# Transformer stack: differential, neighbourhood and grouped attention, LRU, convolution, gated FFN

A Trainium2 kernel in raw Bass, and a series of changes to it. Each change is traced through the code, then its result is given.

The kernel runs a fixed sequence of stages, each a projection, attention, convolution or feed-forward step on activations held in `XT`, with scratch tiles placed at fixed offsets of one shared SBUF region. SP issues the printed weight loads and the loads of `nab`, the PE multiplies tiles split into high and low parts, and the Scalar and Vector engines split weights, empty PSUM and do most of the elementwise work. GpSimd takes powers for the norms, sums squares and masks the neighbourhood bias in `nab`. Every engine has its own program, and named semaphores such as `ot_sq`, `lru_at`, `na_bias` and `h_ready` order them. On the Vector engine, `link` makes a dependent instruction wait for the one before it.

## The inputs

The reference program's inputs, by name, type and shape:

~~~text
x: float32 [1, 256, 1024]
c: float32 [1, 1024]
ada_w: float32 [2, 1024, 3072]
ada_b: float32 [2, 3072]
norm_g: float32 [2, 1024]
final_g: float32 [1024]
t5_table: float32 [4, 32]
even_w_in: float32 [1, 1024, 3072]
even_w_out: float32 [1, 1024, 1024]
da_lam: float32 [1, 4, 64]
da_subln_g: float32 [1, 128]
lru_conv_w: float32 [1, 4, 512]
lru_conv_b: float32 [1, 512]
lru_w_a: float32 [1, 2, 8, 64, 64]
lru_b_a: float32 [1, 2, 512]
lru_w_x: float32 [1, 2, 8, 64, 64]
lru_b_x: float32 [1, 2, 512]
lru_lambda: float32 [1, 2, 512]
odd_w_in: float32 [1, 1024, 4096]
odd_w_out: float32 [1, 1024, 1024]
na_rpb: float32 [1, 16, 15, 31]
c_2: float32 [1, 1024]
ctx_2: float32 [1, 256, 1024]
c_ctx_2: float32 [1024]
mod_w_2: float32 [2, 1024, 9216]
mod_b_2: float32 [2, 9216]
norm_g_2: float32 [2, 3, 1024]
ffn_w13_2: float32 [2, 2, 1024, 5632]
ffn_w2_2: float32 [2, 2, 2816, 1024]
conv_w_in_2: float32 [1, 1024, 3072]
conv_k_2: float32 [1, 3, 1024]
conv_w_out_2: float32 [1, 1024, 1024]
attn_w_qkv_2: float32 [1, 1024, 1536]
attn_q_g_2: float32 [1, 128]
attn_k_g_2: float32 [1, 128]
attn_w_o_2: float32 [1, 1024, 1024]
mlstm_w_in_2: float32 [0, 1024, 3088]
mlstm_b_gate_2: float32 [0, 4, 4]
mlstm_norm_g_2: float32 [0, 1024]
mlstm_w_o_2: float32 [0, 1024, 1024]
~~~

## The kernel

This version passes the check below. Parts that the changes do not touch are left out, as marked.

~~~python
import math
from contextlib import ExitStack
import numpy as np
import concourse.bass as bass
from concourse import mybir
P = 128
D = 1024
KC = D // P
LAT = 256
TOK = 512
QB = LAT // P
FFN = 2816
FC = FFN // P
W2H = FC // 2
HD = 64
EPS = 1e-6
HEAD_SCALE = HD ** -0.5
GQA_SCALE = P ** -0.5
LAM_INIT = 0.8 - 0.6 * math.exp(0.0)
MASKED = -1e30
RPB_R, RPB_C = 15, 31
RAW = 2
SPLIT = 2
GRAW = 4
PER = 4
LEAD = 2
LEADG = 2
_WIDTHS = dict(ada_b=48, norm_g=2 * KC, final_g=KC, mod_b=288, norm_g2=2 * 3 * KC * 2, subln_g=1,
# ... lines 29 to 33 left out
NVEC = _at
STAGES = [
# ... lines 36 to 53 left out
ADA_TILES = 24
FIRST = 2 * KC
# ... lines 56 to 76 left out
def build(nc, A):
    f32, f32r = mybir.dt.float32, mybir.dt.float32r
    ALU, ACT, AX = mybir.AluOpType, mybir.ActivationFunctionType, mybir.AxisListType
    S, ORDER, NTILES, NG = make_stages()
    def stage_of(n):
        return next(s for s in ORDER if s.n0 <= n < s.n0 + s.tiles)
    ctx = ExitStack()
    with ctx:
        def sem(name):
            return ctx.enter_context(nc.semaphore(name))
# ... lines 87 to 92 left out
        XT = sb("XT", [P, KC, TOK])
# ... lines 94 to 115 left out
        def view(name, at, shape, dt=f32):
            n = int(np.prod(shape[1:])) * 4
            assert at + n <= shared_bytes, name
            return nc.alloc_sbuf_tensor_at(name, shape, dt, offset=shared + at)
        KB = 1024
# ... lines 121 to 130 left out
        evtok = view("evtok", 44 * KB, [P, QB, 512])
        xc = view("xc", 48 * KB, [P, 4, LAT])
        gates = view("gates", 52 * KB, [P, 2, 8, LAT])
        aT = view("aT", 68 * KB, [P, 8, LAT])
        tT = view("tT", 76 * KB, [P, 8, LAT])
        OT = view("OT", 84 * KB, [P, 4, LAT])
        dP = view("dP", 30 * KB, [P, 2, QB, LAT])
        od = view("od_proj", 0, [P, 32, LAT])
        nab = view("nab", 32 * KB, [P, 16, 6 * HD])
        natok = view("natok", 56 * KB, [P, QB, D])
        nag = view("nag", 64 * KB, [P, KC, LAT])
        naP = view("naP", 72 * KB, [P, 2, 2, QB, LAT])
        cv = view("cv_proj", 0, [P, 24, TOK])
        cy = view("cy", 48 * KB, [P, 2, TOK])
        gqk = view("gqk", 0, [P, KC * LAT + 2 * TOK])
        gv = view("gv", 12 * KB, [P, 2, TOK])
        gsq = view("gsq", 16 * KB, [P, KC * LAT + 2 * TOK])
        rope = view("rope", 40 * KB, [P, 2 * 512 + P])
        gtok = view("gtok", 46 * KB, [P, 4, 256])
        gP = view("gP", 50 * KB, [P, 2, 4, LAT])
        grot = view("grot", 58 * KB, [P, 2, 512])
        acc = [[ctx.enter_context(nc.psum_tensor(f"acc{a}{b}", [P, 512], f32)) for b in range(2)] for a in range(2)]
        psGT = ctx.enter_context(nc.psum_tensor("psGT", [P, 1024], f32))
        psG = psGT[:, 0:512]
        psN = ctx.enter_context(nc.psum_tensor("psN", [P, 512], f32))
        psT = [psGT[:, 512:1024], ctx.enter_context(nc.psum_tensor("psT1", [P, 512], f32))]
# ... lines 157 to 181 left out
        def V(name, i=0, n=1):
            return vec[:, COL[name] + i:COL[name] + i + n]
        def at(t, i):
            if isinstance(i, int):
                return t[:, i, :]
            return t[:, bass.ds(i, 1), :].rearrange("p a n -> p (a n)")
# ... lines 188 to 197 left out
        def raw_slot(s, u, ahead):
            return (s.n0 + u + ahead) % RAW
        def raw_loads(s, u, i, ahead):
            return i * (16 * PER // RAW) + 16 * ((s.n0 + u + ahead) // RAW + 1)
        def g_bank(c):
            return acc[c // 2][c % 2] if c < 4 else (psN if c == 4 else psG)
        block = ctx.enter_context(nc.Block())
        NORMS = {n: i for i, n in enumerate(["even_in", "odd_in", "ffn0_up", "conv_in", "ffn1_up", "ffn2_up", "gqa_q", "ffn3_up"])}
        SUMMED = {"even_in": 6, "odd_in": 5, "ffn0_up": 5, "conv_in": 6, "ffn1_up": 5, "ffn2_up": 6, "gqa_q": 6, "ffn3_up": 5}
        SUM0 = {n: sum(SUMMED[m] for m in NORMS if NORMS[m] < NORMS[n]) for n in NORMS}
        SQ_TOK = {n: LAT if n in ("even_in", "ffn3_up") else TOK for n in NORMS}
        H_ORDER = ["even_in", "even_out", "odd_in", "odd_out", "ffn0_up", "conv_in", "conv_out", "ffn1_up", "ffn2_up",
# ... lines 210 to 232 left out
        NORM_TOK = {"even_in": LAT, "odd_in": LAT, "ffn0_up": TOK, "conv_in": TOK, "ffn1_up": TOK,
                    "ffn2_up": TOK, "gqa_q": TOK, "ffn3_up": LAT}
        X_FROM = {"odd_in": "even_out", "ffn0_up": "odd_out", "conv_in": "ffn0_down", "ffn1_up": "conv_out",
                  "ffn2_up": "ffn1_down", "gqa_q": "ffn2_down", "ffn3_up": "gqa_out"}
        X_TO = {f: n for n, f in X_FROM.items()}
        def summed_of(s):
            return X_TO.get(s.name)
        SPLIT_EARLY = {S[n].n0 + 1 for n in NORMS}
        class Att:
            def __init__(a, name, groups, maps, keys, q, k, v, probs, bias, scale, feeds):
                a.name, a.groups, a.maps, a.keys, a.kb = name, groups, maps, keys, keys // P
                a.q, a.k, a.v, a.probs, a.bias, a.scale, a.feeds = q, k, v, probs, bias, scale, feeds
# ... lines 245 to 257 left out
                 .rearrange("p (i k) -> p i k", k=HD)[:, :, ::-1], HEAD_SCALE, "odd_out")
        gqa = Att("gqa", KC, 1, TOK, lambda g, m, qb: gqk[:, g * LAT + qb * P:g * LAT + (qb + 1) * P],
                  lambda g, m: gqk[:, KC * LAT + (g // 4) * TOK:KC * LAT + (g // 4 + 1) * TOK],
                  lambda g, m, kb: gtok[:, kb, (g // 4) * P:(g // 4 + 1) * P], lambda b, m, kb: gP[:, b, kb, :],
                  None, GQA_SCALE, "gqa_out")
        L = tmp[:, 0:2, :].rearrange("p b (m k) -> p b m k", m=2)
        PR = tmp[:, 2:4, :]
        lru_xc, lru_gate, lru_at, lru_m2, lru_mult, lru_hs, ev_th, ev_thx = (
            sem(x) for x in ("lru_xc", "lru_gate", "lru_at", "lru_m2", "lru_mult", "lru_hs", "ev_th", "ev_thx"))
        ev_gps, sp_ready, sp_exp, lam_sum, lam_exp = sem("ev_gps"), sem("sp_ready"), sem("sp_exp"), sem("lam_sum"), sem("lam_exp")
        ot_sq, ot_ss, ot_mean, ot_rstd = sem("ot_sq"), sem("ot_ss"), sem("ot_mean"), sem("ot_rstd")
        t5_ps, t5_cp, t5_st = sem("t5_ps"), sem("t5_cp"), sem("t5_st")
        na_bias, na_th, na_sg = sem("na_bias"), sem("na_th"), sem("na_sg")
        g_sq, g_ss, g_mean, g_rstd, g_n, g_rps, g_rot = (sem(x) for x in ("g_sq", "g_ss", "g_mean", "g_rstd", "g_n", "g_rps", "g_rot"))
        cv_center, cv_y, cv_out, cv_hi = sem("cv_center"), sem("cv_y"), sem("cv_out"), sem("cv_hi")
        @block.sync
        def _(sp):
            def load(n, s=None, t=None, u=None):
                if s is None:
                    s = stage_of(n)
                    t, u, slot, w = n - s.n0, None, n % RAW, n - RAW + 1
                else:
                    slot, w = raw_slot(s, u, LEAD), s.n0 + t + LEAD - RAW + 1
                    t = t + LEAD
                if not isinstance(w, int) or w > 0:
# ... lines 283 to 290 left out
            def load_first(i):
                sp.dma_start(afirst[i][:, :, :], A["ada_w"][2 * i:2 * i + 2, :, :].rearrange("n p k -> p n k")).then_inc(a_loaded[i], 16)
            sp.dma_start(cfirst[:, :], A["c"].partition_broadcast(P)).then_inc(ld_c, 16)
            load_first(0)
            sp.dma_start(vec[:, :], A["vec"]).then_inc(ld_vec, 16)
            sp.dma_start(ident[:, :], A["ident"]).then_inc(ld_ident, 16)
            load_first(1)
            sp.dma_start(XT[:, :, 0:LAT], A["x_t"]).then_inc(ld_x, 16)
# ... lines 299 to 315 left out
            def load_bias(r, i):
                src = bass.AP(tensor=A["na_rpb"].tensor, offset=(5 - r + i) * RPB_C + RPB_C // 2 - (HD - 1),
                              ap=[[1, HD], [RPB_R * RPB_C, 16], [1, HD]])
                sp.dma_start(nab[r * HD:(r + 1) * HD, :, i * HD:(i + 1) * HD], src).then_inc(ld_nab, 16)
            for si, s in enumerate(ORDER):
                if s.name == "gqa_q":
                    sp.wait_ge(drained["dve"], S["ffn2_down"].drained1)
                    sp.dma_start(rope[:, :], A["rope"]).then_inc(ld_rope, 16)
                def step(t, u, i, s=s):
                    n = s.n0 + t
                    if isinstance(t, int):
# ... lines 327 to 339 left out
                    if s.name == "odd_in" and isinstance(t, int) and t < 8:
                        if t == 0:
                            sp.wait_ge(g_done, 2 * ADA_TILES)
                            sp.wait_ge(h_ready, H0["even_out"] + KC)
                        for j in ((2 * t, 2 * t + 1) if t < 4 else (t + 4,)):
                            load_bias(*divmod(j, 6))
# ... lines 346 to 350 left out
        def _(pool):
            nc.gpsimd.memset(expo[:, 0:24], -0.5).then_inc(expo_set, 1)
            pool.wait_ge(expo_set, 1)
            def power(out, x, n):
                return nc.gpsimd.tensor_tensor(out, x, expo[:, 0:n], ALU.pow)
            def norm(name):
                i, n = NORMS[name], SQ_TOK[name]
                for k in range(1, SUMMED[name] + 1):
                    pool.wait_ge(n_sq, KC * i + k + 1)
                    if k > 1:
                        pool.wait_ge(n_sum, SUM0[name] + k - 1)
                    nc.gpsimd.tensor_tensor(tmp[:, 2, 0:n], tmp[:, 0 if k == 1 else 2, 0:n], tmp[:, k % 2, 0:n], ALU.add).then_inc(n_sum, 1)
                pool.wait_ge(n_mean, i + 1)
                if name == "odd_in":
                    power(rctx[:, :], means[:, 2:4], 2).then_inc(n_pow, 1)
                if name == "ffn0_up":
                    power(rstd[:, 0:4], means[:, 0:4], 4).then_inc(n_pow, 1)
                    pool.wait_ge(n_pow, 2)
                    nc.gpsimd.tensor_tensor(rstd[:, 4:6], rstd[:, 0:2], rstd[:, 2:4], ALU.mult).then_inc(n_rstd, 1)
                else:
                    power(rstd[:, 0:NORM_TOK[name] // P], means[:, 0:NORM_TOK[name] // P], NORM_TOK[name] // P).then_inc(n_rstd, 1)
            norm("even_in")
            pool.wait_ge(ot_mean, 1)
            power(rstd[:, 0:8], means[:, 0:8], 8).then_inc(ot_rstd, 1)
            norm("odd_in")
            pool.wait_ge(ld_nab, 12 * 16)
            nb = nab[:, :, :].rearrange("p h (i k) -> p (h i) k", k=HD)
            for r in range(2):
                p = slice(r * HD, (r + 1) * HD)
                for k, (base, ch, step, lo, hi) in enumerate((
                        (8 + HD - 1, -1, -1, 16, HD),
                        (7 - HD + 1, 1, 1, 0, 48))):
                    part = nb[p, :, lo:hi]
                    ins = nc.gpsimd.affine_select(out=part, in_=part, compare_op=ALU.is_ge, fill=MASKED,
                                                  base=base + step * lo, pattern=[[0, 96], [step, hi - lo]],
                                                  channel_multiplier=ch)
                    ins.then_inc(na_bias, 1)
                    pool.wait_ge(na_bias, 2 * r + k + 1)
            norm("ffn0_up")
            norm("conv_in")
            pool.wait_ge(drained["act"], S["conv_in"].drained1)
            for k in range(KC):
                nc.gpsimd.tensor_tensor(cv[:, 16 + k, :], cv[:, 8 + k, :], cv[:, 16 + k, :], ALU.mult).then_inc(cv_center, 1)
            norm("ffn1_up")
            norm("ffn2_up")
            norm("gqa_q")
            pool.wait_ge(g_mean, 1)
            power(rstd[:, 0:24], means[:, 0:24], 24).then_inc(g_rstd, 1)
            norm("ffn3_up")
        @block.scalar
        def _(act):
            chain = [0]
            def link(ins):
                chain[0] += 1
                ins.then_inc(ach, 1)
                act.wait_ge(ach, chain[0])
            def split(n, s=None, t=None, u=None, i=None, early=False):
                if s is None:
                    if n >= NTILES or (n in SPLIT_EARLY and not early):
# ... lines 410 to 417 left out
                f = s.blocks * P
                nc.scalar.activation(Wh[:, half, 0:f], raw[:, slot, 0:f], ACT.Copy).then_inc(hi_ready, 1)
            def next_split(s, t, u, i):
                if isinstance(t, int):
                    split(s.n0 + t + 1)
                else:
                    split(None, s, t, u, i)
            def project(s, dst, beside=None):
                def step(t, u, i):
                    next_split(s, t, u, i)
                    if beside:
                        beside(t)
                    act.wait_ge(tile_done, s.n0 + t + 1)
                    for j in range(2):
                        ins = nc.scalar.activation(dst(t * 2 + j), acc[u % 2][j][:, 0:s.tokens], ACT.Copy)
                    ins.then_inc(drained["act"], 1)
                tiles(act, s, PER, 1, step, head=s.tiles if beside else 1)
            def square(name, k):
# ... lines 436 to 438 left out
                if k >= 2:
                    act.wait_ge(n_sum, SUM0[name] + max(k - 2, 1))
                if name == "ffn0_up":
                    nc.scalar.activation(tmp[:, k % 2, 0:LAT], XT[:, k, 0:LAT], ACT.Square)
# ... lines 443 to 446 left out
            def splits(s):
                name = summed_of(s)
                for t in range(s.tiles):
                    next_split(s, t, t % PER, t // PER)
                    if name is None or t == 0:
                        continue
                    if s.tiles < KC:
                        act.wait_ge(drained["dve"], s.drained0 + t)
                        for k in range(2 * t - 2, 2 * t):
                            square(name, k)
                    elif t % 2 == 0:
                        act.wait_ge(drained["dve"], s.drained0 + t)
                        square(name, t // 2 - 1)
                if name is not None:
                    act.wait_ge(drained["dve"], s.drained1)
                    for k in range(KC - 2 if s.tiles < KC else KC - 1, KC):
                        square(name, k)
            def norm(name, squares=None):
                i, n = NORMS[name], NORM_TOK[name]
                split(S[name].n0 + 1, early=True)
                for k in range(KC):
                    act.wait_ge(n_t, KC * i + k + 1)
                    for h in range(n // LAT):
                        c = slice(h * LAT, (h + 1) * LAT)
                        ins = nc.scalar.activation(Hh[:, k, c], tmp[:, k % 2, c], ACT.Identity, bias=affine(name, k, h)[1])
                    ins.then_inc(n_hi, 1)
            def ffn_up(s):
                def step(t, u, i):
                    next_split(s, t, u, i)
                    act.wait_ge(tile_done, s.n0 + t + 1)
# ... lines 477 to 479 left out
                    act.wait_ge(ffn_hf, s.ffn0 + t + 1)
                    nc.scalar.activation(at3(hidh, t, s.tokens), tmp[:, 3, 0:s.tokens], ACT.Copy).then_inc(ffn_hi, 1)
                tiles(act, s, PER, 1, step, head=1)
            def at3(x, t, n):
# ... lines 484 to 486 left out
            def exps(a, u):
                act.wait_ge(a.maxed, u + 1)
                if u >= 2:
                    act.wait_ge(a.turned, u - 1)
                for m in range(a.maps):
                    src = L[:, u % 2, m, :] if a.bias else acc[u % 2][0][:, 0:a.keys]
                    ins = nc.scalar.activation(PR[:, u % 2, m * a.keys:(m + 1) * a.keys], src, ACT.Exp,
                                               bias=nmx[:, u * a.maps + m:u * a.maps + m + 1],
                                               scale=1.0 if a.bias else a.scale,
                                               accum_out=sums[:, u * a.maps + m:u * a.maps + m + 1])
                ins.then_inc(a.exped, 1)
            def copies(a, u):
                g, qb = divmod(u, QB)
                act.wait_ge(a.turned, u + 1)
                if g >= 2:
                    act.wait_ge(a.mixed, g - 1)
                nt = 1 if a is diff else a.maps
                for m in range(nt):
                    dst = a.probs(g % 2, m, slice(0, a.kb))[:, :, qb * P:(qb + 1) * P]
                    src = psT[u % 2][:, m * a.kb * P:(m + 1) * a.kb * P].rearrange("p (a n) -> p a n", n=P)
                    ins = nc.scalar.activation(dst, src, ACT.Copy)
                ins.then_inc(a.copied, 1)
            def attention(a, beside=None):
                exps(a, 0)
                for u in range(a.units):
                    if u + 1 < a.units:
                        exps(a, u + 1)
                    if beside:
                        beside(u)
                    copies(a, u)
            act.wait_ge(drained["dve"], 1)
            nc.scalar.activation(small[:, 0:1], ones[:, 0:1], ACT.Tanh)
            act.wait_ge(ld_c, 16)
            nc.scalar.activation(ctanh[:, 0, :], cfirst[:, :], ACT.Tanh, scale=0.5).then_inc(c_tanh, 1)
            act.wait_ge(ld_x, 16)
            for k in range(KC):
                square("even_in", k)
            split(0)
            norm("even_in")
            def beside_even_in(t):
                if t == 3:
                    act.wait_ge(ld_cb, 32)
                    nc.scalar.activation(ctanh[:, 1:3, :], cb[:, :, :], ACT.Tanh, scale=0.5).then_inc(c_tanh, 1)
                if t == 5:
                    act.wait_ge(sp_ready, 1)
                    nc.scalar.activation(lsc[:, 8:16], lsc[:, 0:8], ACT.Exp, scale=-1.0).then_inc(sp_exp, 1)
            project(S["even_in"], lambda m: at(ev, m), beside_even_in)
            act.wait_ge(lam_sum, 1)
            nc.scalar.activation(lam[:, 2:4], lam[:, 0:2], ACT.Exp).then_inc(lam_exp, 1)
            act.wait_ge(t5_ps, 1)
            nc.scalar.activation(t5in[0:4, 516:516 + 511], psN[0:4, 0:511], ACT.Copy).then_inc(t5_cp, 1)
            act.wait_ge(t5_cp, 1)
            act.dma_start(A["t5_rows"], t5in[0:4, 516:516 + 511]).then_inc(t5_st, 16)
            act.wait_ge(t5_st, 16)
            src = bass.AP(tensor=A["t5_rows"].tensor, offset=0, ap=[[1, P], [511, 4], [1, LAT + P]])
            act.dma_start(t5b[:, :, :], src).then_inc(ld_t5, 16)
            for kb in range(QB):
                act.wait_ge(diff.vturned, kb + 1)
                nc.scalar.activation(evtok[:, kb, :], psT[kb][:, :], ACT.Copy).then_inc(diff.vcopied, 1)
            for i in range(16):
                act.wait_ge(lru_gate, i // 2 * 2 + 2)
                nc.scalar.activation(gates[:, i // 8, i % 8, :], acc[(i // 4) % 2][(i // 2) % 2][:, (i % 2) * LAT:(i % 2 + 1) * LAT],
                                     ACT.Tanh, scale=0.5, bias=lsc[:, 16 + i:17 + i]).then_inc(ev_thx, 1)
            act.wait_ge(ev_thx, 16)
            def decay(i):
                nc.scalar.activation(aT[:, i, :], gates[:, 0, i, :], ACT.Exp, scale=lsc[:, 32 + i:33 + i], bias=lsc[:, 32 + i:33 + i])
                nc.scalar.activation(tT[:, i, :], gates[:, 0, i, :], ACT.Tanh, scale=sp4[:, i:i + 1], bias=sp4[:, i:i + 1]).then_inc(lru_at, 1)
            attention(diff, decay)
            act.wait_ge(diff.taken, 4)
            nc.scalar.activation(tmp[:, 0:2, :].rearrange("p a n -> p (a n)"), OT[:, :, :].rearrange("p a n -> p (a n)"),
                                 ACT.Square).then_inc(ot_sq, 1)
            sga = tmp[:, 2:4, :].rearrange("p a (b n) -> p (a b) n", n=LAT)
            nc.scalar.activation(sga, ev[:, 12:16, :], ACT.Tanh, scale=0.5).then_inc(ev_th, 1)
            act.wait_ge(lru_m2, 1)
            nc.scalar.activation(tT[:, :, :], tT[:, :, :], ACT.Sqrt).then_inc(lru_mult, 1)
            act.wait_ge(lru_hs, 1)
            nc.scalar.activation(aT[:, 0:4, :], ev[:, 20:24, :], ACT.Tanh, scale=0.5).then_inc(ev_th, 1)
            splits(S["even_out"])
            norm("odd_in")
            project(S["odd_in"], lambda m: at(od, m))
            act.wait_ge(drained["act"], S["odd_in"].drained1)
            nc.scalar.activation(nag[:, :, :], od[:, 24:32, :], ACT.Tanh, scale=0.5).then_inc(na_th, 1)
            for i in range(4):
                kb, hf = divmod(i, 2)
                act.wait_ge(na.vturned, i + 1)
                nc.scalar.activation(natok[:, kb, hf * 512:(hf + 1) * 512], psT[i % 2][:, :], ACT.Copy).then_inc(na.vcopied, 1)
            attention(na)
            splits(S["odd_out"])
            norm("ffn0_up")
            ffn_up(S["ffn0_up"])
            splits(S["ffn0_down"])
            norm("conv_in")
            project(S["conv_in"], lambda m: at(cv, m))
            for k in range(KC + 1):
                if k < KC:
                    act.wait_ge(cv_center, k + 1)
                    if k >= 2:
                        act.wait_ge(h_ready, H0["conv_out"] + k - 1)
                    nc.scalar.activation(cy[:, k % 2, :], cv[:, 16 + k, :], ACT.Copy, scale=V("conv_k", 3 * k + 1)).then_inc(cv_y, 1)
                if k >= 1:
                    act.wait_ge(cv_out, k)
                    nc.scalar.activation(Hh[:, k - 1, :], cy[:, (k - 1) % 2, :], ACT.Copy).then_inc(cv_hi, 1)
            splits(S["conv_out"])
            norm("ffn1_up")
# ... lines 591 to 615 left out
        def _(dve):
            chain = [0]
            def link(ins):
                chain[0] += 1
                ins.then_inc(dch, 1)
                dve.wait_ge(dch, chain[0])
            def stt(out, a, s, b, op0, op1):
                return nc.vector.scalar_tensor_tensor(out=out, in0=a, scalar=s, in1=b, op0=op0, op1=op1)
            def split(n, s=None, t=None, u=None, i=None, early=False):
                if s is None:
                    if n >= NTILES or (n in SPLIT_EARLY and not early):
# ... lines 627 to 640 left out
            def take_modulation(g, n, u, first):
# ... lines 642 to 649 left out
                else:
                    dst, bias = at_[:, bass.ds(c, n)], vec[:, bass.ds(c + b, n)]
                nc.vector.tensor_tensor(dst, gres[u % 2][:, 0:n], bias, ALU.add).then_inc(g_taken, 1)
            def dot(g, slot, loads, u, q, first):
                dve.wait_ge(g_loaded[slot], loads)
# ... lines 655 to 665 left out
            def modulation_of(s, t, u, i):
                if s.gemv:
# ... lines 668 to 672 left out
                    take_modulation(g, s.gemv, u, first)
            def splits(s, beside=None):
                def step(t, u, i):
                    next_split(s, t, u, i)
                    if beside:
                        beside(t)
                    modulation_of(s, t, u, i)
                tiles(dve, s, PER, 1, step, head=s.tiles if beside else 1)
            def norm(name, meanwhile=None):
                i, n = NORMS[name], NORM_TOK[name]
                dve.wait_ge(n_ss, i + 1)
                if name == "ffn0_up":
                    link(nc.vector.tensor_scalar(means[:, 0:2], psN[:, 0:2], 1.0 / D, EPS, ALU.mult, ALU.add))
                    link(nc.vector.reciprocal(means[:, 4:6], means[:, 0:2]))
                    link(stt(means[:, 2:4], psN[:, 2:4], 1.0 / D, means[:, 4:6], ALU.mult, ALU.mult))
                    nc.vector.tensor_scalar(means[:, 2:4], means[:, 2:4], EPS, None, ALU.add).then_inc(n_mean, 1)
                else:
                    b = SQ_TOK[name] // P
                    nc.vector.tensor_scalar(means[:, 0:b], psN[:, 0:b], 1.0 / D, EPS, ALU.mult, ALU.add).then_inc(n_mean, 1)
                if meanwhile:
                    meanwhile()
                split(S[name].n0 + 1, early=True)
                dve.wait_ge(n_spread, i + 1)
                def scaled(k):
                    for h in range(n // LAT):
                        c = slice(h * LAT, (h + 1) * LAT)
                        ins = stt(tmp[:, k % 2, c], XT[:, k, c], affine(name, k, h)[0], psN[:, c], ALU.mult, ALU.mult)
                    ins.then_inc(n_t, 1)
                base = KC * i
                scaled(0)
                for k in range(KC):
                    if k + 1 < KC:
                        if k > 0:
                            dve.wait_ge(h_ready, H0[name] + k)
                        scaled(k + 1)
                    dve.wait_ge(n_hi, base + k + 1)
                    for h in range(n // LAT):
                        c = slice(h * LAT, (h + 1) * LAT)
                        ins = stt(Hl[:, k, c], tmp[:, k % 2, c], affine(name, k, h)[1], Hh[:, k, c].bitcast(f32), ALU.add, ALU.subtract)
                    ins.then_inc(h_ready, 1)
                if name == "ffn0_up":
                    for k in range(KC):
                        stt(XT[:, k, 0:LAT], XT[:, k, 0:LAT], V("final_g", k), psT[1][:, 0:LAT], ALU.mult, ALU.mult)
            def residual(s):
                def step(t, u, i):
                    next_split(s, t, u, i)
                    modulation_of(s, t, u, i)
                    dve.wait_ge(tile_done, s.n0 + t + 1)
                    for j in range(2):
                        for h in range(s.tokens // LAT):
                            c = slice(h * LAT, (h + 1) * LAT)
                            ins = stt(XT[:, 2 * t + j, c], acc[u % 2][j][:, c], gate(s.name, 2 * t + j, h), XT[:, 2 * t + j, c],
                                      ALU.mult, ALU.add)
                    ins.then_inc(drained["dve"], 1)
                for t in range(s.tiles):
                    step(t, t % 4, t // 4)
# ... lines 729 to 793 left out
            def two_parts(k, value, width=LAT):
                link(nc.vector.tensor_copy(Hh[:, k, 0:width], value))
                nc.vector.tensor_tensor(Hl[:, k, 0:width], value, Hh[:, k, 0:width].bitcast(f32), ALU.subtract).then_inc(h_ready, 1)
            def take(a, g):
                dve.wait_ge(a.mixed, g + 1)
# ... lines 799 to 801 left out
                elif a is na:
                    v = od[:, 24 + g, :]
                    link(stt(v, o, 0.5, v, ALU.mult, ALU.mult))
                    link(nc.vector.tensor_copy(Hh[:, g, 0:LAT], v))
                    nc.vector.tensor_tensor(Hl[:, g, 0:LAT], v, Hh[:, g, 0:LAT].bitcast(f32), ALU.subtract).then_inc(h_ready, 1)
                else:
                    link(nc.vector.tensor_copy(Hh[:, g, 0:LAT], o))
                    nc.vector.tensor_tensor(Hl[:, g, 0:LAT], o, Hh[:, g, 0:LAT].bitcast(f32), ALU.subtract).then_inc(h_ready, 1)
            def attention(a):
                maxes(a, 0)
                for u in range(a.units):
                    if u + 1 < a.units:
                        maxes(a, u + 1)
                    normalise(a, u)
                    if u >= 2 and u % 2 == 0:
                        take(a, u // 2 - 1)
                take(a, a.groups - 1)
# ... lines 819 to 827 left out
            def mod_scale(l, sub):
                dve.wait_ge(g_taken, takes((2 + l * 3 + sub) * ADA_TILES + 2 * KC - 1))
                sc = mod[:, l, (sub * 3 + 1) * KC:(sub * 3 + 2) * KC, :].rearrange("p m b -> p (m b)")
                link(stt(sc, sc, 1.0, V("norm_g2", (l * 3 + sub) * 2 * KC, 2 * KC), ALU.add, ALU.mult))
# ... lines 832 to 853 left out
            def final_scale():
                link(nc.vector.tensor_tensor(fgs[:, :], mod[:, 0, KC:2 * KC, 0], V("final_g", 0, KC), ALU.mult))
            def softplus_argument():
                lv = V("lru_lambda", 0, 8)
                link(nc.vector.tensor_scalar(lsc[:, 40:48], lv, -1.0, None, ALU.mult))
                nc.vector.tensor_tensor(lsc[:, 0:8], lv, lsc[:, 40:48], ALU.max).then_inc(sp_ready, 1)
            def softplus():
                dve.wait_ge(sp_exp, 1)
# ... lines 862 to 896 left out
                x, y = ev[:, 16 + c, :], xc[:, c, :]
                link(nc.vector.tensor_scalar(y, x, V("conv_w", c * 4 + 2), V("conv_b", c), ALU.mult, ALU.add))
                link(stt(y[:, 2:], x[:, :LAT - 2], V("conv_w", c * 4 + 0), y[:, 2:], ALU.mult, ALU.add))
                link(stt(y[:, 1:], x[:, :LAT - 1], V("conv_w", c * 4 + 1), y[:, 1:], ALU.mult, ALU.add))
                stt(y[:, :LAT - 1], x[:, 1:], V("conv_w", c * 4 + 3), y[:, :LAT - 1], ALU.mult, ALU.add).then_inc(lru_xc, 1)
            dve.wait_ge(ld_t5, 16)
            attention(diff)
            dve.wait_ge(lru_xc, 4)
            dve.wait_ge(ev_thx, 16)
            for r in range(2):
                gx = gates[:, 1, 4 * r:4 * r + 4, :]
                link(stt(gx, gx, 1.0, xc[:, :, :], ALU.add, ALU.mult))
            dve.wait_ge(lru_at, 8)
            d_ = gates[:, 0, :, :]
            link(nc.vector.tensor_tensor(d_, aT[:, :, :], aT[:, :, :], ALU.mult))
            link(stt(tT[:, :, :], d_, 1.0, tT[:, :, :], ALU.add, ALU.mult))
            nc.vector.tensor_scalar(tT[:, :, :], tT[:, :, :], 1e-30, None, ALU.max).then_inc(lru_m2, 1)
            dve.wait_ge(ot_ss, 1)
            nc.vector.tensor_scalar(means[:, 0:8], psN[:, 0:8], 1.0 / P, EPS, ALU.mult, ALU.add).then_inc(ot_mean, 1)
            dve.wait_ge(ev_th, 1)
            sga = tmp[:, 2:4, :].rearrange("p a (b n) -> p (a b) n", n=LAT)
            link(stt(sga, sga, 1.0, ev[:, 12:16, :], ALU.add, ALU.mult))
            dve.wait_ge(ot_spread, 1)
            for j in range(2):
                o2 = OT[:, 2 * j:2 * j + 2, :].rearrange("p a n -> p (a n)")
                link(stt(o2, o2, lam[:, 5:6], acc[0][j][:, :], ALU.mult, ALU.mult))
            link(stt(OT[:, :, :], OT[:, :, :], 0.5, sga, ALU.mult, ALU.mult))
            for c in range(4):
                two_parts(c, OT[:, c, :])
            dve.wait_ge(lru_mult, 1)
            u_ = gates[:, 1, :, :]
            link(stt(u_, u_, 0.5, tT[:, :, :], ALU.mult, ALU.mult))
# ... lines 929 to 933 left out
            link(ins)
            nc.vector.tensor_tensor(gates[:, 1, 0:4, :], gates[:, 0, 0:4, :], gates[:, 0, 4:8, :], ALU.add).then_inc(lru_hs, 1)
            dve.wait_ge(ev_th, 2)
            link(stt(aT[:, 0:4, :], aT[:, 0:4, :], 1.0, ev[:, 20:24, :], ALU.add, ALU.mult))
            link(stt(gates[:, 1, 0:4, :], gates[:, 1, 0:4, :], 0.5, aT[:, 0:4, :], ALU.mult, ALU.mult))
            for c in range(4):
                two_parts(4 + c, gates[:, 1, c, :])
            residual(S["even_out"])
            norm("odd_in")
            splits(S["odd_in"])
            dve.wait_ge(drained["act"], S["odd_in"].drained1)
            dve.wait_ge(na_th, 1)
            link(stt(od[:, 24:32, :], nag[:, :, :], 1.0, od[:, 24:32, :], ALU.add, ALU.mult))
            dve.wait_ge(na_bias, 4)
            attention(na)
            residual(S["odd_out"])
            norm("ffn0_up", lambda: (mod_scale(0, 0), final_scale()))
            ffn_up(S["ffn0_up"])
            mod_gate(0, 0)
            ffn_down(S["ffn0_down"])
            norm("conv_in", lambda: mod_scale(0, 1))
            splits(S["conv_in"])
            dve.wait_ge(drained["act"], S["conv_in"].drained1)
            def rest(k):
                dve.wait_ge(cv_hi, k + 1)
                nc.vector.tensor_tensor(Hl[:, k, :], cy[:, k % 2, :], Hh[:, k, :].bitcast(f32), ALU.subtract).then_inc(h_ready, 1)
            for k in range(KC):
                dve.wait_ge(cv_y, k + 1)
# ... lines 962 to 989 left out
            for c in range(5):
                def part(x):
                    return x[:, c * 512:(c + 1) * 512] if c < 4 else \
                        x[:, KC * LAT:KC * LAT + 2 * TOK].rearrange("p (h n) -> p h n", h=2)[:, :, 0:LAT]
# ... lines 994 to 1010 left out
        def _(pe):
            def mm(out, lhsT, rhs, start, stop):
                return nc.tensor.matmul(out, lhsT, rhs, start=start, stop=stop)
            def three(out, half, blk, xh, xl, first, last):
# ... lines 1015 to 1018 left out
                return mm(out, wl, xh, False, last)
            def linear(s, together=False):
                if together:
                    pe.wait_ge(h_ready, H0[s.name] + KC)
                c = slice(s.t0, s.t0 + s.tokens)
                def step(t, u, i):
                    n = s.n0 + t
                    pe.wait_ge(lo_ready, n + 1)
                    if not isinstance(t, int) or s.drained0 + t > 1:
                        pe.wait_ge(drained[s.by], s.drained0 + t - 1)
                    for k in range(KC):
                        if u == 0 and not together:
                            pe.wait_ge(h_ready, H0[s.name] + k + 1)
                        for j in range(2):
                            last = three(acc[u % 2][j][:, 0:s.tokens], u % 2, j * KC + k, Hh[:, k, c], Hl[:, k, c], k == 0, k == KC - 1)
                    last.then_inc(tile_done, 1)
                tiles(pe, s, SPLIT, 0, step, head=1 if s.drained0 == 0 else 0)
                if s.name in ("even_in", "odd_in"):
                    pe.wait_ge(g_taken, s.round0 + s.tiles)
            def ffn_down(s):
                up = S[s.name.replace("down", "up")]
                c = slice(0, s.tokens)
                def step(t, u, i):
                    pe.wait_ge(lo_ready, s.n0 + t + 1)
                    if isinstance(t, int) and t < 2:
# ... lines 1044 to 1065 left out
            def norm(name):
                i = NORMS[name]
                if SUMMED[name] < KC - 2 or name == "even_in":
                    sum_of_sums(name)
                for k in range(SUMMED[name] + 1, KC):
                    pe.wait_ge(n_sq, KC * i + k + 1)
                    ins = sum_of(name, tmp[:, k % 2, :], False, k == KC - 1)
                ins.then_inc(n_ss, 1)
                pe.wait_ge(n_rstd, i + 1)
                if name == "ffn0_up":
                    pe.wait_ge(n_pow, 1)
                    for b in range(QB):
                        spread(psT[1][:, b * P:(b + 1) * P], rstd, b)
                        spread(psN[:, b * P:(b + 1) * P], rstd, 4 + b)
                        ins = spread(psN[:, LAT + b * P:LAT + (b + 1) * P], rctx, b)
                else:
                    for b in range(NORM_TOK[name] // P):
                        ins = spread(psN[:, b * P:(b + 1) * P], rstd, b)
                ins.then_inc(n_spread, 1)
            def scores(a, u):
                g, qb = divmod(u, QB)
                if u >= 2:
                    pe.wait_ge(a.maxed if a.bias else a.exped, u - 1)
                for m in range(a.maps):
                    ins = mm(acc[u % 2][m][:, 0:a.keys], a.q(g, m, qb), a.k(g, m), True, True)
                ins.then_inc(a.scored, 1)
            def turn(a, u):
                pe.wait_ge(a.normed, u + 1)
                if u >= 2:
                    pe.wait_ge(a.copied, u - 1)
                n = (1 if a is diff else a.maps) * a.kb
                for i in range(n):
                    ins = nc.tensor.transpose(psT[u % 2][:, i * P:(i + 1) * P], PR[:, u % 2, i * P:(i + 1) * P], ident[:, :])
                ins.then_inc(a.turned, 1)
            def mix(a, g):
                pe.wait_ge(a.copied, QB * (g + 1))
                if g >= 1:
                    pe.wait_ge(a.taken if a is diff else h_ready, (0 if a is diff else H0[a.feeds]) + g)
                o = psN[:, 0:LAT]
                for m in range(1 if a is diff else a.maps):
# ... lines 1106 to 1108 left out
                ins.then_inc(a.mixed, 1)
            def attention(a):
                scores(a, 0)
                scores(a, 1)
                for u in range(a.units):
                    if u + 2 < a.units:
                        scores(a, u + 2)
                    if u >= 2 and u % 2 == 0:
                        mix(a, u // 2 - 1)
                    turn(a, u)
                mix(a, a.groups - 1)
# ... lines 1120 to 1123 left out
            pe.wait_ge(ld_even, 48)
            mm(psN[0:4, 0:511], t5in[0:32, 512:516], t5in[0:32, 0:511], True, True).then_inc(t5_ps, 1)
            pe.wait_ge(drained["act"], S["even_in"].drained1)
            for kb in range(QB):
                for c in range(4):
                    ins = nc.tensor.transpose(psT[kb][:, c * P:(c + 1) * P], ev[:, 8 + c, kb * P:(kb + 1) * P], ident[:, :])
                ins.then_inc(diff.vturned, 1)
            for i in range(16):
                if i < 8:
# ... lines 1133 to 1138 left out
            pe.wait_ge(t5_cp, 1)
            pe.wait_ge(diff.vcopied, 2)
            attention(diff)
            pe.wait_ge(ot_sq, 1)
            pe.wait_ge(diff.taken, 4)
            for b in range(8):
                ins = mm(psN[:, b:b + 1], tmp[:, b // 4, (b % 4) * P:(b % 4 + 1) * P], ones[:, 0:1], True, True)
# ... lines 1146 to 1150 left out
            linear(S["even_out"], together=True)
            norm("odd_in")
            linear(S["odd_in"])
            pe.wait_ge(drained["act"], S["odd_in"].drained1)
            for i in range(4):
                kb, hf = divmod(i, 2)
                if i >= 2:
                    pe.wait_ge(na.vcopied, i - 1)
                for c in range(4):
                    ins = nc.tensor.transpose(psT[i % 2][:, c * P:(c + 1) * P], od[:, 16 + 4 * hf + c, kb * P:(kb + 1) * P], ident[:, :])
                ins.then_inc(na.vturned, 1)
            pe.wait_ge(na.vcopied, 4)
            attention(na)
            linear(S["odd_out"])
            norm("ffn0_up")
            linear(S["ffn0_up"])
            ffn_down(S["ffn0_down"])
            norm("conv_in")
            linear(S["conv_in"])
            linear(S["conv_out"])
            norm("ffn1_up")
            linear(S["ffn1_up"])
            ffn_down(S["ffn1_down"])
            norm("ffn2_up")
            linear(S["ffn2_up"])
# ... lines 1176 to 1196 left out
            for c in range(5):
                pe.wait_ge(g_n, max(c + 1, 3) if c < 4 else 6)
                if c >= 2:
                    pe.wait_ge(g_rot, c - 1)
                x = gqk[:, c * 512:(c + 1) * 512] if c < 4 else \
                    gqk[:, KC * LAT:KC * LAT + 2 * TOK].rearrange("p (h n) -> p h n", h=2)[:, :, 0:LAT]
                mm(acc[c % 2][0][:, :], rope[:, 1024:1024 + P], x, True, True).then_inc(g_rps, 1)
            pe.wait_ge(g_rot, 5)
            pe.wait_ge(gqa.vcopied, 2)
# ... lines 1206 to 1231 left out
def kernel(**inputs):
# ... lines 1233 to 1236 left out
    def cols(a):
        return np.ascontiguousarray(a.reshape(-1, P).T)
# ... lines 1239 to 1241 left out
    def gated(w):
        return np.ascontiguousarray(w.reshape(KC, P, 2, FC, P).transpose(3, 1, 2, 0, 4)).reshape(FC, P, -1)
    def down(w):
        return np.ascontiguousarray(w.reshape(2, W2H, P, KC, P).transpose(3, 0, 2, 1, 4)).reshape(2 * KC, P, -1)
# ... lines 1246 to 1248 left out
    def tokens(a):
        return np.ascontiguousarray(a.reshape(LAT, KC, P).transpose(2, 1, 0))
# ... lines 1251 to 1284 left out
    A = {}
    feeds = {}
    for name, a in arrays.items():
        feeds["in_" + name] = np.ascontiguousarray(a)
        A[name] = nc.dram_tensor("in_" + name, a.shape, f32, kind="ExternalInput").ap()
    A["t5_rows"] = nc.dram_tensor("t5_rows", (4, 511), f32, kind="Internal").ap()
    A["out"] = nc.dram_tensor("out_x", (P, KC, LAT), f32, kind="ExternalOutput").ap()
# ... lines 1292 to 1296 left out
~~~

## The check

Each version is built for the chip and then run in the instruction-level simulator with its race detector on. The run must end, and the outputs must be finite and agree with the reference within bounds. A version can fail by a data race (a PSUM bank conflict among them), a semaphore race, a deadlock, NaN or inf, wrong values, a read of memory that it has not written, or a refusal by the build. The simulator fills memory that was never written with NaN and refuses most reads of bytes that still belong to an earlier tile.

## Change 1, to the kernel above

This one passes the check and is taken as given; a later change starts from it.

~~~diff
--- before.py
+++ after.py
@@ -140,6 +140,9 @@
         natok = view("natok", 56 * KB, [P, QB, D])
         nag = view("nag", 64 * KB, [P, KC, LAT])
         naP = view("naP", 72 * KB, [P, 2, 2, QB, LAT])
+        namask = view("namask", 80 * KB, [P, HD])
+        namaskr = view("namaskr", 81 * KB, [P, 4, HD], f32r)
+        identr = view("identr", 82 * KB, [P, P], f32r)
         cv = view("cv_proj", 0, [P, 24, TOK])
         cy = view("cy", 48 * KB, [P, 2, TOK])
         gqk = view("gqk", 0, [P, KC * LAT + 2 * TOK])
@@ -267,7 +270,7 @@
         ev_gps, sp_ready, sp_exp, lam_sum, lam_exp = sem("ev_gps"), sem("sp_ready"), sem("sp_exp"), sem("lam_sum"), sem("lam_exp")
         ot_sq, ot_ss, ot_mean, ot_rstd = sem("ot_sq"), sem("ot_ss"), sem("ot_mean"), sem("ot_rstd")
         t5_ps, t5_cp, t5_st = sem("t5_ps"), sem("t5_cp"), sem("t5_st")
-        na_bias, na_th, na_sg = sem("na_bias"), sem("na_th"), sem("na_sg")
+        na_bias, na_masked, na_th = sem("na_bias"), sem("na_masked"), sem("na_th")
         g_sq, g_ss, g_mean, g_rstd, g_n, g_rps, g_rot = (sem(x) for x in ("g_sq", "g_ss", "g_mean", "g_rstd", "g_n", "g_rps", "g_rot"))
         cv_center, cv_y, cv_out, cv_hi = sem("cv_center"), sem("cv_y"), sem("cv_out"), sem("cv_hi")
         @block.sync
@@ -372,20 +375,17 @@
             norm("even_in")
             pool.wait_ge(ot_mean, 1)
             power(rstd[:, 0:8], means[:, 0:8], 8).then_inc(ot_rstd, 1)
-            norm("odd_in")
-            pool.wait_ge(ld_nab, 12 * 16)
-            nb = nab[:, :, :].rearrange("p h (i k) -> p (h i) k", k=HD)
+            pool.wait_ge(h_ready, H0["even_out"] + KC)
+            nc.gpsimd.memset(namask[:, :], 0.0).then_inc(na_bias, 1)
             for r in range(2):
                 p = slice(r * HD, (r + 1) * HD)
-                for k, (base, ch, step, lo, hi) in enumerate((
-                        (8 + HD - 1, -1, -1, 16, HD),
-                        (7 - HD + 1, 1, 1, 0, 48))):
-                    part = nb[p, :, lo:hi]
-                    ins = nc.gpsimd.affine_select(out=part, in_=part, compare_op=ALU.is_ge, fill=MASKED,
-                                                  base=base + step * lo, pattern=[[0, 96], [step, hi - lo]],
-                                                  channel_multiplier=ch)
-                    ins.then_inc(na_bias, 1)
+                for k, (base, ch, step, lo, hi) in enumerate(((8, -1, 1, 0, 48), (7, 1, -1, 16, HD))):
                     pool.wait_ge(na_bias, 2 * r + k + 1)
+                    part = namask[p, lo:hi]
+                    nc.gpsimd.affine_select(out=part, in_=part, compare_op=ALU.is_ge, fill=MASKED, base=base + step * lo,
+                                            pattern=[[step, hi - lo]], channel_multiplier=ch).then_inc(na_bias, 1)
+            pool.wait_ge(na_bias, 5)
+            norm("odd_in")
             norm("ffn0_up")
             norm("conv_in")
             pool.wait_ge(drained["act"], S["conv_in"].drained1)
@@ -563,6 +563,11 @@
             nc.scalar.activation(aT[:, 0:4, :], ev[:, 20:24, :], ACT.Tanh, scale=0.5).then_inc(ev_th, 1)
             splits(S["even_out"])
             norm("odd_in")
+            act.wait_ge(na_bias, 5)
+            nc.scalar.activation(identr[:, :], ident[:, :], ACT.Copy)
+            for i in range(4):
+                ins = nc.scalar.activation(namaskr[:, i, :], namask[:, :], ACT.Copy)
+            ins.then_inc(na_masked, 1)
             project(S["odd_in"], lambda m: at(od, m))
             act.wait_ge(drained["act"], S["odd_in"].drained1)
             nc.scalar.activation(nag[:, :, :], od[:, 24:32, :], ACT.Tanh, scale=0.5).then_inc(na_th, 1)
@@ -1087,7 +1092,9 @@
                 if u >= 2:
                     pe.wait_ge(a.maxed if a.bias else a.exped, u - 1)
                 for m in range(a.maps):
-                    ins = mm(acc[u % 2][m][:, 0:a.keys], a.q(g, m, qb), a.k(g, m), True, True)
+                    if a is na:
+                        mm(acc[u % 2][m][:, 0:a.keys], identr[:, :], namaskr[:, :, :].rearrange("p i k -> p (i k)"), True, False)
+                    ins = mm(acc[u % 2][m][:, 0:a.keys], a.q(g, m, qb), a.k(g, m), a is not na, True)
                 ins.then_inc(a.scored, 1)
             def turn(a, u):
                 pe.wait_ge(a.normed, u + 1)
@@ -1160,6 +1167,7 @@
                     ins = nc.tensor.transpose(psT[i % 2][:, c * P:(c + 1) * P], od[:, 16 + 4 * hf + c, kb * P:(kb + 1) * P], ident[:, :])
                 ins.then_inc(na.vturned, 1)
             pe.wait_ge(na.vcopied, 4)
+            pe.wait_ge(na_masked, 1)
             attention(na)
             linear(S["odd_out"])
             norm("ffn0_up")
~~~

## Change 2, on top of change 1

~~~diff
--- before.py
+++ after.py
@@ -911,13 +911,14 @@
             for r in range(2):
                 gx = gates[:, 1, 4 * r:4 * r + 4, :]
                 link(stt(gx, gx, 1.0, xc[:, :, :], ALU.add, ALU.mult))
-            dve.wait_ge(lru_at, 8)
-            d_ = gates[:, 0, :, :]
-            link(nc.vector.tensor_tensor(d_, aT[:, :, :], aT[:, :, :], ALU.mult))
-            link(stt(tT[:, :, :], d_, 1.0, tT[:, :, :], ALU.add, ALU.mult))
-            nc.vector.tensor_scalar(tT[:, :, :], tT[:, :, :], 1e-30, None, ALU.max).then_inc(lru_m2, 1)
             dve.wait_ge(ot_ss, 1)
             nc.vector.tensor_scalar(means[:, 0:8], psN[:, 0:8], 1.0 / P, EPS, ALU.mult, ALU.add).then_inc(ot_mean, 1)
+            dve.wait_ge(lru_at, 1)
+            d_ = gates[:, 0, :, :]
+            link(nc.vector.tensor_scalar(d_, tT[:, :, :], 1.0, 0.5, ALU.add, ALU.mult))
+            link(nc.vector.reciprocal(d_, d_))
+            link(nc.vector.tensor_tensor(tT[:, :, :], tT[:, :, :], d_, ALU.mult))
+            nc.vector.tensor_scalar(tT[:, :, :], tT[:, :, :], 1e-30, None, ALU.max).then_inc(lru_m2, 1)
             dve.wait_ge(ev_th, 1)
             sga = tmp[:, 2:4, :].rearrange("p a (b n) -> p (a b) n", n=LAT)
             link(stt(sga, sga, 1.0, ev[:, 12:16, :], ALU.add, ALU.mult))
@@ -949,7 +950,7 @@
             dve.wait_ge(drained["act"], S["odd_in"].drained1)
             dve.wait_ge(na_th, 1)
             link(stt(od[:, 24:32, :], nag[:, :, :], 1.0, od[:, 24:32, :], ALU.add, ALU.mult))
-            dve.wait_ge(na_bias, 4)
+            dve.wait_ge(ld_nab, 12 * 16)
             attention(na)
             residual(S["odd_out"])
             norm("ffn0_up", lambda: (mod_scale(0, 0), final_scale()))
~~~

The Vector engine now computes the factor in `tT` from `tT` alone, after `ot_mean` and a wait for `lru_at` at 1, and waits for `ld_nab` before `attention(na)`. Two things are to be checked: whether all eight `decay` calls have finished before `gates[:, 0]` is overwritten and `tT` read, and whether the `ld_nab` wait covers every write to `nab` that `attention(na)` depends on.

Each `decay(i)` issues an `ACT.Exp` into `aT[:, i, :]` and an `ACT.Tanh` into `tT[:, i, :]`, both reading `gates[:, 0, i, :]`. `attention(diff, decay)` issues all eight pairs, and only then does the Scalar engine reach the `ACT.Square` that carries `ot_sq`. The PE passes `pe.wait_ge(ot_sq, 1)` before its matmuls into `psN[:, b:b + 1]`, and `ot_ss` guards the Vector engine's read of those columns.

The Trainium skill's page "PSUM — Partial Sum Buffer" states that ScalarE's queue is strict FIFO and that an attached increment fires on completion. The sixteen decay activations therefore precede `ot_sq`, and `dve.wait_ge(ot_ss, 1)` stands before `d_` is written and `tT` read. The low count on `lru_at` loses nothing. The lines that fill the two decay columns are left out; with the columns opposite in sign, `aT` holds a = exp(-y) and `tT` holds t = tanh(y), and the new 2t/(1 + t) equals the old t(a² + 1).

GpSimd's selects act on `namask` in the version it starts from, so the printed writers of `nab` are the `load_bias` DMAs: two for each `t` below 4, one for each `t` from 4 to 7, twelve in all. Each adds 16 to `ld_nab`. A count of 192 needs all twelve complete, and that wait precedes `attention(na)`.

Verdict: it passes the check.

Result: the version passed the check.

## Change 3, to the kernel above

~~~diff
--- before.py
+++ after.py
@@ -506,13 +506,11 @@
                     src = psT[u % 2][:, m * a.kb * P:(m + 1) * a.kb * P].rearrange("p (a n) -> p a n", n=P)
                     ins = nc.scalar.activation(dst, src, ACT.Copy)
                 ins.then_inc(a.copied, 1)
-            def attention(a, beside=None):
+            def attention(a):
                 exps(a, 0)
                 for u in range(a.units):
                     if u + 1 < a.units:
                         exps(a, u + 1)
-                    if beside:
-                        beside(u)
                     copies(a, u)
             act.wait_ge(drained["dve"], 1)
             nc.scalar.activation(small[:, 0:1], ones[:, 0:1], ACT.Tanh)
@@ -547,11 +545,12 @@
                 act.wait_ge(lru_gate, i // 2 * 2 + 2)
                 nc.scalar.activation(gates[:, i // 8, i % 8, :], acc[(i // 4) % 2][(i // 2) % 2][:, (i % 2) * LAT:(i % 2 + 1) * LAT],
                                      ACT.Tanh, scale=0.5, bias=lsc[:, 16 + i:17 + i]).then_inc(ev_thx, 1)
+            attention(diff)
             act.wait_ge(ev_thx, 16)
-            def decay(i):
+            for i in range(8):
                 nc.scalar.activation(aT[:, i, :], gates[:, 0, i, :], ACT.Exp, scale=lsc[:, 32 + i:33 + i], bias=lsc[:, 32 + i:33 + i])
-                nc.scalar.activation(tT[:, i, :], gates[:, 0, i, :], ACT.Tanh, scale=sp4[:, i:i + 1], bias=sp4[:, i:i + 1]).then_inc(lru_at, 1)
-            attention(diff, decay)
+                ins = nc.scalar.activation(tT[:, i, :], gates[:, 0, i, :], ACT.Tanh, scale=sp4[:, i:i + 1], bias=sp4[:, i:i + 1])
+            ins.then_inc(lru_at, 1)
             act.wait_ge(diff.taken, 4)
             nc.scalar.activation(tmp[:, 0:2, :].rearrange("p a n -> p (a n)"), OT[:, :, :].rearrange("p a n -> p (a n)"),
                                  ACT.Square).then_inc(ot_sq, 1)
@@ -906,13 +905,14 @@
             for r in range(2):
                 gx = gates[:, 1, 4 * r:4 * r + 4, :]
                 link(stt(gx, gx, 1.0, xc[:, :, :], ALU.add, ALU.mult))
-            dve.wait_ge(lru_at, 8)
-            d_ = gates[:, 0, :, :]
-            link(nc.vector.tensor_tensor(d_, aT[:, :, :], aT[:, :, :], ALU.mult))
-            link(stt(tT[:, :, :], d_, 1.0, tT[:, :, :], ALU.add, ALU.mult))
-            nc.vector.tensor_scalar(tT[:, :, :], tT[:, :, :], 1e-30, None, ALU.max).then_inc(lru_m2, 1)
             dve.wait_ge(ot_ss, 1)
             nc.vector.tensor_scalar(means[:, 0:8], psN[:, 0:8], 1.0 / P, EPS, ALU.mult, ALU.add).then_inc(ot_mean, 1)
+            dve.wait_ge(lru_at, 1)
+            d_ = gates[:, 0, :, :]
+            link(nc.vector.tensor_scalar(d_, tT[:, :, :], 1.0, 0.5, ALU.add, ALU.mult))
+            link(nc.vector.reciprocal(d_, d_))
+            link(nc.vector.tensor_tensor(tT[:, :, :], tT[:, :, :], d_, ALU.mult))
+            nc.vector.tensor_scalar(tT[:, :, :], tT[:, :, :], 1e-30, None, ALU.max).then_inc(lru_m2, 1)
             dve.wait_ge(ev_th, 1)
             sga = tmp[:, 2:4, :].rearrange("p a (b n) -> p (a b) n", n=LAT)
             link(stt(sga, sga, 1.0, ev[:, 12:16, :], ALU.add, ALU.mult))
@@ -944,7 +944,7 @@
             dve.wait_ge(drained["act"], S["odd_in"].drained1)
             dve.wait_ge(na_th, 1)
             link(stt(od[:, 24:32, :], nag[:, :, :], 1.0, od[:, 24:32, :], ALU.add, ALU.mult))
-            dve.wait_ge(na_bias, 4)
+            dve.wait_ge(ld_nab, 12 * 16)
             attention(na)
             residual(S["odd_out"])
             norm("ffn0_up", lambda: (mod_scale(0, 0), final_scale()))
~~~

The decay activations move after `attention(diff)` with one `lru_at` increment, the `tT` factor is computed from `tT` alone, and the wait before `attention(na)` changes from `na_bias` to `ld_nab`. Two things are to be checked: whether the one `lru_at` increment covers all eight iterations, and whether every write to `nab`, by DMA and by GpSimd, precedes the Vector engine's reads.

`ins.then_inc(lru_at, 1)` stands after the loop, so it sits on the Tanh of `i` = 7. The Scalar engine's queue is strict FIFO, so the fifteen activations ahead of it are done when it fires, and `dve.wait_ge(lru_at, 1)` covers all of `aT`, `tT` and the reads of `gates[:, 0]`.

`nab` has two kinds of writer. Twelve `load_bias` DMAs bring `ld_nab` to 192. GpSimd then passes its own `pool.wait_ge(ld_nab, 12 * 16)` and runs four `affine_select` instructions with `out=part, in_=part`, which write `MASKED` into `nab` in place and bring `na_bias` to 4.

The Vector engine now waits for `ld_nab` at 192, the very value that releases GpSimd's first select. `drained["act"]` and `na_th` come from the Scalar engine. The latest GpSimd instruction that the printed waits put before the PE's scores is the one that carries `n_rstd` in `norm("odd_in")`, which GpSimd issues before the selects. Only GpSimd still waits on `na_bias`. So `maxes(a, 0)` for `na` reads `nab` with nothing ordering it after the select of `r` = 0, `k` = 0: a data race that can read unmasked bias.

Verdict: it fails with a data race.

Result: the version failed with a data race.

~~~text
RaceCondition: Single-core race (core 0)
READ(nab_94) without proper synchronization with prior op WRITE(nab_94) which is Pool instruction #22, but this READ is only synchronized with Pool instructions through #21.
Prior Instruction I-1204 :  PL TensorScalarAffineSelect out=[dt.float32@nab_94_set+16:[[6144, 64], [64, 96], [1, 48]]] in=[R[Pool_val_-246811958_1205], dt.float32@nab_94_set+16:[[6144, 64], [64, 96], [1, 48]]] base=55 pattern=[[0, 96], [-1, 48]] channel_multiplier=-1 compare_op=AluOpType.is_ge fill_value=nan  update:S[na_bias]++1
[cut]
~~~

## Change 4, to the kernel above

~~~diff
--- before.py
+++ after.py
@@ -511,8 +511,6 @@
                 for u in range(a.units):
                     if u + 1 < a.units:
                         exps(a, u + 1)
-                    if beside:
-                        beside(u)
                     copies(a, u)
             act.wait_ge(drained["dve"], 1)
             nc.scalar.activation(small[:, 0:1], ones[:, 0:1], ACT.Tanh)
@@ -547,11 +545,12 @@
                 act.wait_ge(lru_gate, i // 2 * 2 + 2)
                 nc.scalar.activation(gates[:, i // 8, i % 8, :], acc[(i // 4) % 2][(i // 2) % 2][:, (i % 2) * LAT:(i % 2 + 1) * LAT],
                                      ACT.Tanh, scale=0.5, bias=lsc[:, 16 + i:17 + i]).then_inc(ev_thx, 1)
+            attention(diff)
             act.wait_ge(ev_thx, 16)
-            def decay(i):
+            for i in range(8):
                 nc.scalar.activation(aT[:, i, :], gates[:, 0, i, :], ACT.Exp, scale=lsc[:, 32 + i:33 + i], bias=lsc[:, 32 + i:33 + i])
-                nc.scalar.activation(tT[:, i, :], gates[:, 0, i, :], ACT.Tanh, scale=sp4[:, i:i + 1], bias=sp4[:, i:i + 1]).then_inc(lru_at, 1)
-            attention(diff, decay)
+                ins = nc.scalar.activation(tT[:, i, :], gates[:, 0, i, :], ACT.Tanh, scale=sp4[:, i:i + 1], bias=sp4[:, i:i + 1])
+            ins.then_inc(lru_at, 1)
             act.wait_ge(diff.taken, 4)
             nc.scalar.activation(tmp[:, 0:2, :].rearrange("p a n -> p (a n)"), OT[:, :, :].rearrange("p a n -> p (a n)"),
                                  ACT.Square).then_inc(ot_sq, 1)
@@ -906,13 +905,14 @@
             for r in range(2):
                 gx = gates[:, 1, 4 * r:4 * r + 4, :]
                 link(stt(gx, gx, 1.0, xc[:, :, :], ALU.add, ALU.mult))
-            dve.wait_ge(lru_at, 8)
-            d_ = gates[:, 0, :, :]
-            link(nc.vector.tensor_tensor(d_, aT[:, :, :], aT[:, :, :], ALU.mult))
-            link(stt(tT[:, :, :], d_, 1.0, tT[:, :, :], ALU.add, ALU.mult))
-            nc.vector.tensor_scalar(tT[:, :, :], tT[:, :, :], 1e-30, None, ALU.max).then_inc(lru_m2, 1)
             dve.wait_ge(ot_ss, 1)
             nc.vector.tensor_scalar(means[:, 0:8], psN[:, 0:8], 1.0 / P, EPS, ALU.mult, ALU.add).then_inc(ot_mean, 1)
+            dve.wait_ge(lru_at, 1)
+            d_ = gates[:, 0, :, :]
+            link(nc.vector.tensor_scalar(d_, tT[:, :, :], 1.0, 0.5, ALU.add, ALU.mult))
+            link(nc.vector.reciprocal(d_, d_))
+            link(nc.vector.tensor_tensor(tT[:, :, :], tT[:, :, :], d_, ALU.mult))
+            nc.vector.tensor_scalar(tT[:, :, :], tT[:, :, :], 1e-30, None, ALU.max).then_inc(lru_m2, 1)
             dve.wait_ge(ev_th, 1)
             sga = tmp[:, 2:4, :].rearrange("p a (b n) -> p (a b) n", n=LAT)
             link(stt(sga, sga, 1.0, ev[:, 12:16, :], ALU.add, ALU.mult))
~~~

The decay activations become a loop after `attention(diff)` with one `lru_at` increment, and the Vector engine computes the `tT` factor from `tT` alone, after `ot_mean`. Two things are to be checked: whether the single `lru_at` increment covers all eight writes of `aT` and `tT`, and whether the new order of waits on `ot_ss`, `lru_at` and `lru_m2` leaves no engine waiting in a cycle.

The loop issues sixteen activations, an Exp into `aT[:, i, :]` and a Tanh into `tT[:, i, :]` for each `i`, and the one increment sits on the last Tanh. The Trainium skill's page "PSUM — Partial Sum Buffer" gives ScalarE a strict FIFO queue and has attached increments fire on completion. `lru_at` at 1 therefore means that all sixteen are done, including their reads of `gates[:, 0]`, before the Vector engine writes `d_`.

`attention(diff)` on the Scalar engine needs none of the decay results. After it come the loop, `diff.taken` at 4, which the Vector engine's own `attention(diff)` supplies before its new waits, then `ot_sq` and the first `ev_th`. Only then does the Scalar engine wait for `lru_m2`.

The PE's sums need `ot_sq` and `diff.taken`, both already given. The Vector engine passes `ot_ss`, gives `ot_mean`, passes `lru_at` and gives `lru_m2`; nothing it waits for up to there lies behind the Scalar engine's `lru_m2` wait. GpSimd, past `norm("even_in")`, needs only `ot_mean` for `ot_rstd`. Each wait has a supplier that is ahead of it, so no circle forms. The lines that fill the two decay columns are left out; with the columns opposite in sign, `aT` holds a = exp(-y) and `tT` holds t = tanh(y), and the new 2t/(1 + t) equals the old t(a² + 1).

Verdict: it passes the check.

Result: the version passed the check.

## Change 5, to the kernel above

~~~diff
--- before.py
+++ after.py
@@ -906,13 +906,14 @@
             for r in range(2):
                 gx = gates[:, 1, 4 * r:4 * r + 4, :]
                 link(stt(gx, gx, 1.0, xc[:, :, :], ALU.add, ALU.mult))
-            dve.wait_ge(lru_at, 8)
-            d_ = gates[:, 0, :, :]
-            link(nc.vector.tensor_tensor(d_, aT[:, :, :], aT[:, :, :], ALU.mult))
-            link(stt(tT[:, :, :], d_, 1.0, tT[:, :, :], ALU.add, ALU.mult))
-            nc.vector.tensor_scalar(tT[:, :, :], tT[:, :, :], 1e-30, None, ALU.max).then_inc(lru_m2, 1)
             dve.wait_ge(ot_ss, 1)
             nc.vector.tensor_scalar(means[:, 0:8], psN[:, 0:8], 1.0 / P, EPS, ALU.mult, ALU.add).then_inc(ot_mean, 1)
+            dve.wait_ge(lru_at, 1)
+            d_ = gates[:, 0, :, :]
+            link(nc.vector.tensor_scalar(d_, tT[:, :, :], 1.0, 0.5, ALU.add, ALU.mult))
+            link(nc.vector.reciprocal(d_, d_))
+            link(nc.vector.tensor_tensor(tT[:, :, :], tT[:, :, :], d_, ALU.mult))
+            nc.vector.tensor_scalar(tT[:, :, :], tT[:, :, :], 1e-30, None, ALU.max).then_inc(lru_m2, 1)
             dve.wait_ge(ev_th, 1)
             sga = tmp[:, 2:4, :].rearrange("p a (b n) -> p (a b) n", n=LAT)
             link(stt(sga, sga, 1.0, ev[:, 12:16, :], ALU.add, ALU.mult))
~~~

The Vector engine computes the `tT` factor from `tT` with a reciprocal instead of from `aT`, after `ot_mean` and with the `lru_at` wait lowered from 8 to 1. Two things are to be checked: whether all eight `decay` calls are ordered before the overwrite of `gates[:, 0]` and the read of `tT`, and whether the new expression equals the old product of `tT` and `aT` squared plus one.

`decay` is still called from `attention(diff, decay)`, and each call adds 1 to `lru_at`, so a count of 1 speaks for the first call only. The wait that the move puts in front of `d_` is `dve.wait_ge(ot_ss, 1)`, which guards `psN[:, 0:8]`. The PE writes those columns after `pe.wait_ge(ot_sq, 1)`, and `ot_sq` sits on an `ACT.Square` issued after all eight calls. The Trainium skill's page "PSUM — Partial Sum Buffer" makes ScalarE's queue strict FIFO and an attached increment a completion signal, so all sixteen decay activations are finished once `ot_ss` is seen.

Each decay activation takes `gates[:, 0, i, :]` plus 1, times a column: `lsc[:, 32 + i:33 + i]` for the Exp and `sp4[:, i:i + 1]` for the Tanh. The lines that fill these columns are left out; with the columns opposite in sign, a = exp(-y) and t = tanh(y). Then t = (1 - a²)/(1 + a²), so the old product t(a² + 1) is 1 - a², the quantity that `ACT.Sqrt` takes.

The new lines form d = (t + 1)/2, its reciprocal 2/(1 + t), and 2t/(1 + t). Since 1 + a² = 2/(1 + t), this is again 1 - a². Each line is linked to the next, and the floor of `1e-30` is kept.

Verdict: it passes the check.

Result: the version passed the check.
